# A change to a kernel

A Trainium2 kernel in raw Bass. Each change is traced through the code before it is run; then its result is given, and at the end why.

## The inputs

From the reference program:

~~~python
D_MODEL = 2048
BATCH = 1
SEQ = 256
DEPTH = 1
N_MIXERS = 2
EPS = 1e-6
ML_HEADS = 8
ML_DQK = 128
ML_DV = 256
ML_CHUNK = 64
GATE_CAP = 15.0
SW_HEADS = 32
SW_KV_HEADS = 4
SW_HEAD_DIM = 64
SW_WINDOW = 128
SW_BLOCK = 128
D_FF = 5632
CONV_WIDTH = 3
kernel_name = "hybrid_mlstm_swa_convffn_adaln"
_drawn_inputs = setup_inputs
def setup_inputs(seed: int = 0) -> dict:
    key = jax.random.key(seed)
    ks = jax.random.split(key, 24)
    D, F = D_MODEL, D_FF
    H = ML_HEADS
    ml_in = 2 * H * ML_DQK + 2 * H * ML_DV + 2 * H
    sw_in = (SW_HEADS + 2 * SW_KV_HEADS) * SW_HEAD_DIM
    def nrm(k, shape, scale):
        return jax.random.normal(k, shape, jnp.float32) * scale
    f_bias = jnp.linspace(3.0, 6.0, H, dtype=jnp.float32)
    gate_bias = jnp.concatenate([nrm(ks[4], (H,), 0.1), f_bias + nrm(ks[5], (H,), 0.1)])
    return {
        "x": nrm(ks[0], (BATCH, SEQ, D), 1.0),
        "c": nrm(ks[1], (BATCH, D), 1.0),
        "l0_w_mod": nrm(ks[2], (D, 6 * D), 0.5 * D ** -0.5),
        "l0_b_mod": nrm(ks[3], (6 * D,), 0.01),
        "l0_w_in": nrm(ks[6], (D, ml_in), D ** -0.5),
        "l0_gate_bias": gate_bias,
        "l0_h_norm": 1.0 + nrm(ks[7], (H * ML_DV,), 0.02),
        "l0_w_out": nrm(ks[8], (H * ML_DV, D), (H * ML_DV) ** -0.5),
        "l0_w_up": nrm(ks[9], (D, 2 * F), D ** -0.5),
        "l0_conv_w": nrm(ks[10], (CONV_WIDTH, 2 * F), CONV_WIDTH ** -0.5),
        "l0_conv_b": nrm(ks[11], (2 * F,), 0.01),
        "l0_w_down": nrm(ks[12], (F, D), F ** -0.5),
        "l1_w_mod": nrm(ks[13], (D, 6 * D), 0.5 * D ** -0.5),
        "l1_b_mod": nrm(ks[14], (6 * D,), 0.01),
        "l1_w_qkv": nrm(ks[15], (D, sw_in), D ** -0.5),
        "l1_q_norm": 1.0 + nrm(ks[16], (SW_HEAD_DIM,), 0.02),
        "l1_k_norm": 1.0 + nrm(ks[17], (SW_HEAD_DIM,), 0.02),
        "l1_sinks": nrm(ks[18], (SW_HEADS,), 1.0),
        "l1_w_out": nrm(ks[19], (SW_HEADS * SW_HEAD_DIM, D), (SW_HEADS * SW_HEAD_DIM) ** -0.5),
        "l1_w_up": nrm(ks[20], (D, 2 * F), D ** -0.5),
        "l1_conv_w": nrm(ks[21], (CONV_WIDTH, 2 * F), CONV_WIDTH ** -0.5),
        "l1_conv_b": nrm(ks[22], (2 * F,), 0.01),
        "l1_w_down": nrm(ks[23], (F, D), F ** -0.5),
    }
def setup_inputs(seed=0):
    import zlib
    import numpy as np
    out = dict(_drawn_inputs(seed))
    spreads = {}
    factors = {'l0_b_mod': 4.938, 'l0_h_norm': 78.974, 'l0_conv_b': 87.613}
    for name, (base, spread) in spreads.items():
        noise = np.random.default_rng([zlib.crc32(name.encode()), seed]).standard_normal(out[name].shape)
        drawn = base * np.exp(spread * noise) if base else spread * noise
        out[name] = __import__('jax').numpy.asarray(drawn.astype(out[name].dtype))
    for name, factor in factors.items():
        out[name] = (out[name] * factor).astype(out[name].dtype)
    return out
~~~

## The kernel

This version passes the check below. Parts that the changes do not touch are left out, as marked.

~~~python
import concourse.bass as bass
from concourse import mybir
from contextlib import ExitStack
def hybrid_mlstm_convffn_adaln_kernel(nc, x_d, c_d, w_mod, b_mod, w_in, gate_bias, h_norm, w_out,
                                      w_up, conv_w, conv_b, w_down, out_d):
    f32 = mybir.dt.float32
    f32r = mybir.dt.float32r
    ALU = mybir.AluOpType
    ACT = mybir.ActivationFunctionType
    ds = bass.ds
    P = 128
    SEQ, D = x_d.shape[1], x_d.shape[2]
    TB = SEQ // P
    KT = D // P
    H = gate_bias.shape[0] // 2
    DV = h_norm.shape[0] // H
    DK = (w_in.shape[1] - 2 * H * DV - 2 * H) // (2 * H)
    F = w_down.shape[0]
    FT = F // P
    COL_K, COL_V, COL_O, COL_G = H * DK, 2 * H * DK, 2 * H * DK + H * DV, 2 * H * DK + 2 * H * DV
    EPS, GATE_CAP = 1e-6, 15.0
    QUARTER = 512
# ... lines 23 to 25 left out
    K_FIRST = 6
    PAIRS = (K_FIRST // 2, (KT - K_FIRST) // 2)
    PASS = ([("V", j) for j in range(4)] + [("O", j) for j in range(4)]
# ... lines 29 to 31 left out
    STRIPS = len(PASS[0])
    V_PASS1 = STRIPS * PAIRS[0]
    V_VO = V_PASS1 + 4 * PAIRS[1]
    V_OUT = V_PASS1 + STRIPS * PAIRS[1]
# ... lines 36 to 50 left out
    SUMS_AT = (7, 11)
# ... lines 52 to 61 stand in the diff
    assert len(MOD_SLOT) == 3 * KT
    MOD_WIDE = 2 * KT
# ... lines 64 to 79 stand in the diff
            return ctx.enter_context(nc.semaphore(name))
        KB = 1024
        BASE = (nc.sbuf_base + 63) // 64 * 64
        def place(name, shape, offset, dt=f32):
            return nc.alloc_sbuf_tensor_at(name, shape, dt, offset=BASE + offset)
        raw = place("raw", [P, 4, UNIT], 0)
# ... lines 86 to 93 stand in the diff
        g_bc = place("g_bc", [P, D], 96 * KB)
        m_bc = [place(f"m_bc{h}", [P, SEQ], ROW_KB[h] * KB) for h in range(H)]
        x = place("x", [P, TB, D], 104 * KB)
        hm = place("hm", [P, KT, 2, SEQ], 120 * KB, f32r)
        hm_hi, hm_lo = hm[:, :, 0, :], hm[:, :, 1, :]
        hm_full = place("hm_full", [P, KT, 2, SEQ], 120 * KB)
        xnT = hm_full[:, :, 1, :]
# ... lines 101 to 138 left out
        ident = place("ident", [P, P], tail)
# ... lines 140 to 146 stand in the diff
        c_wide = place("c_wide", [P, KT // 4 + 1, P], V_END)
# ... lines 148 to 151 left out
        cT = place("cT", [P, KT], tail + 6144)
        hnT = place("hnT", [P, KT], tail + 6208)
        cvT = place("cvT", [P, 4 * 2 * FT], tail + 6272)
        scale_p = place("scale_p", [P, KT], tail + 7680)
        shift_p = place("shift_p", [P, KT], tail + 7744)
# ... lines 157 to 160 left out
        ps = ctx.enter_context(nc.psum_tensor("ps", [P, 8, 512], f32))
# ... lines 162 to 169 left out
        pool_step = sem("pool_step")
# ... lines 171 to 177 stand in the diff
        raw_done = sem("raw_done")
        w_hi_made = sem("w_hi_made")
        half_done = sem("half_done")
# ... lines 181 to 187 left out
        colsum_done = sem("colsum_done")
# ... lines 189 to 192 left out
        sc_made = sem("sc_made")
# ... lines 194 to 197 left out
        xT_ready = sem("xT_ready")
        xT_copied = sem("xT_copied")
# ... lines 200 to 203 left out
        hm_hi_made, hm_scaled, hm_made = sem("hm_hi_made"), sem("hm_scaled"), sem("hm_made")
# ... lines 205 to 215 left out
        rows_summed, rows_copied = sem("rows_summed"), sem("rows_copied")
# ... lines 217 to 234 left out
        SUM_BANK = (3, 0)
# ... lines 236 to 239 left out
        def mod_place(k):
# ... lines 241 to 250 left out
            return mod_raw[:, s, :], mod_in[s], K_THREE // 2 + turn + 1
        def raw_half(v):
# ... lines 253 to 269 stand in the diff
            behind = n == 1 and k >= 2
            c0 = (k - 2 if behind else k) * WIDE[n]
            return ps[:, SUM_BANK[n] + int(behind), c0:c0 + WIDE[n]]
# ... lines 273 to 285 left out
        def wait_from_1(engine, semaphore, count):
            if count > 0:
                engine.wait_ge(semaphore, count)
# ... lines 289 to 296 left out
        def _(sp):
# ... lines 298 to 322 left out
            def wait_m0(i):
                added, summed = m0_added(i)
                sp.wait_ge(m0_used, added)
                sp.wait_ge(m0_summed, summed)
            def load_m0(i):
# ... lines 328 to 330 left out
                if i == 15:
                    for j in range(2):
                        sp.dma_start(m0[:, i % 8, j * M0_COLS:(j + 1) * M0_COLS],
                                     w_mod[rows + j * P:rows + (j + 1) * P,
                                           MOD_ORDER[n]:MOD_ORDER[n] + M0_COLS])\
                          .then_inc(m0_last if j else m0_in[i % 8], 16)
                    return
# ... lines 338 to 360 stand in the diff
                    sp.wait_ge(raw_done, RAW0 + vh - 6 + 1)
                sp.dma_start(raw_half(vh)
                             .rearrange("p (k n) -> p k n", k=2),
                             w_in[2 * kp * P:2 * (kp + 1) * P, col:col + QUARTER]
                             .rearrange("(k p) n -> p k n", p=P)).then_inc(half_in[vh % 8], 16)
# ... lines 366 to 373 stand in the diff
                load(U_UP[n] + r, a_src(w_up, col), KT, plus)
            for t in range(TB):
# ... lines 376 to 391 stand in the diff
                load_due_mods(V_OUT + 2 * r)
                load_due_mods(V_OUT + 2 * r + 1)
                if r == 10:
                    sp.wait_ge(hT_ready, H)
                    for t in range(TB):
                        sp.dma_start(x[:, t, :], x_d[0, t * P:(t + 1) * P, :]).then_inc(x_in[t], 16)
# ... lines 398 to 445 left out
        def _(pool):
# ... lines 447 to 460 left out
            def clear_acc(n):
                nc.gpsimd.memset(acc[:, n % 2, :], 0.0).then_inc(acc_cleared, 1)
                pool.wait_ge(acc_cleared, n + 1)
                col = MOD_ORDER[n]
                pool.dma_start(acc[0:1, n % 2, :], b_mod[col:col + D].rearrange("(a n) -> a n", a=1))\
                    .then_inc(acc_ready[n % 2], 16)
            pool.wait_ge(sq_made, TB)
# ... lines 468 to 480 stand in the diff
                    hi = wg[:, n, j, :].rearrange("p (k h) -> p k h", h=H)
                    lo = wg[:, n, 2 + j, :].rearrange("p (k h) -> p k h", h=H)
# ... lines 483 to 488 stand in the diff
# ... lines 489 to 523 left out
            def add_y(i):
                for t in range(TB):
                    pool.wait_ge(y_scaled, 4 + 2 * i + t + 1)
                    part = x[:, t, ds(i * QUARTER, QUARTER)]
                    nc.gpsimd.tensor_tensor(part, part, y_tmp[:, t, :], ALU.add).then_inc(x_added, 1)
            for t in range(TB):
                pool.wait_ge(x_in[t], 32)
# ... lines 531 to 537 stand in the diff
            for n, tiles in enumerate(CHUNKS):
                with pool.Fori(0, tiles // 2) as i:
                    for k in range(2):
                        pair = F_TILE[n] + k
                        part = ds((2 * i + k) * SEQ, SEQ)
# ... lines 543 to 556 left out
        def _(act):
            def split_hi(v, plus=0):
                if v >= 2 * N_UNITS:
                    return
                if v < V_OUT:
                    act.wait_ge(half_in[v % 8], 16 * (v // 8 + 1))
                elif v % 2 == 0:
                    act.wait_ge(raw_in[v // 2 % 4], 16 * ((v - V_OUT) // 8 + 1) + 2 * plus)
                if v >= 2 * U_LAST:
                    act.wait_ge(raw_gated, 2 * (v - 2 * U_LAST) + 2)
                nc.scalar.activation(w_hi[:, v % 4, :], raw_half(v), ACT.Copy).then_inc(w_hi_made, 1)
# ... lines 568 to 573 left out
            def slot_hi(p):
                wait_from_1(act, half_done, p)
                split_hi(p + 3)
# ... lines 577 to 585 left out
            def normalise(n):
                act.wait_ge(rstd_made, n + 1)
                for t in range(TB):
                    nc.scalar.activation(xn0[:, t, :], x[:, t, :], ACT.Copy,
                                         scale=rstd[:, t:t + 1]).then_inc(xn_made, 1)
            def copy_xT0():
                for g in range(KT // 2):
                    act.wait_ge(xT_ready, g + 1)
                    nc.scalar.activation(xnT[:, 2 * g:2 * g + 2, :],
                                         ps[:, 4 + g % 4, :].rearrange("p (k t) -> p k t", k=2),
                                         ACT.Copy).then_inc(xT_copied, 1)
            def modulate_hi(n, first, last):
                for k in range(first, last):
# ... lines 599 to 604 stand in the diff
# ... lines 605 to 610 left out
            nc.scalar.activation(cT[:], ps[:, 0, 0:KT], ACT.Copy).then_inc(params_made, 1)
# ... lines 612 to 621 left out
            nc.scalar.activation(hnT[:], ps[:, 1, 0:KT], ACT.Copy).then_inc(params_made, 1)
            copy_xT0()
            def scale_shift(n, count, src, out, plus_one):
                act.wait_ge(colsum_done, count)
                if plus_one:
                    nc.scalar.activation(out, src, ACT.Copy, bias=1.0).then_inc(sc_made, 1)
                else:
# ... lines 629 to 643 stand in the diff
                             .then_inc(evac0, 1)
            def seed_strip(m):
                if m == STRIPS:
                    act.wait_ge(evac0, 2 * (STRIPS - 1))
                elif m == STRIPS + 1:
                    act.wait_ge(evac0, 2 * STRIPS)
# ... lines 650 to 654 left out
            def take_strip(m):
                for b in range(2):
                    nc.scalar.activation(strip_sums(1, m)[b], bank_heads(1, m, b), ACT.Copy)\
                             .then_inc(evac1, 1)
                if m + 2 < 2 * STRIPS:
                    seed_strip(m + 2)
# ... lines 661 to 690 left out
            def copy_kqT(s):
# ... lines 692 to 694 left out
                for b in range(2):
# ... lines 696 to 744 stand in the diff
                nc.scalar.activation(g_rows[n][:], ps[:, bank, :], ACT.Copy).then_inc(g_copied, 1)
# ... lines 746 to 807 left out
            for f in range(33):
# ... lines 809 to 814 left out
# ... lines 815 to 831 stand in the diff
                if f in (20, 23, 29):
                    take_z((20, 23, 29).index(f))
# ... lines 834 to 840 left out
            for k in range(KT):
                act.wait_ge(t_made, k + 1)
                nc.scalar.activation(hm_hi[:, k, :], xnT[:, k, :], ACT.Identity,
                                     bias=shift_p[:, k:k + 1]).then_inc(hm_hi_made, 1)
# ... lines 845 to 854 stand in the diff
            def take_y(n, q):
                if n:
                    act.wait_ge(y_seeded, 2 * (4 * (n - 1) + q) + 2)
                for t in range(TB):
                    nc.scalar.activation(y_acc[:, t, q * QUARTER:(q + 1) * QUARTER],
                                         ps[:, 2 * (q % 2) + t, :], ACT.Copy).then_inc(y_taken, 1)
# ... lines 861 to 946 left out
        def _(dve):
# ... lines 948 to 973 left out
            def add_m0(i):
# ... lines 975 to 978 left out
                part = acc[:, n, 0:M0_COLS]
                for j in m0_adds(i):
                    if i == 15 and j == 1:
                        dve.wait_ge(m0_last, 16)
                    wait_from_1(dve, m0_used, m0_added(i - 1)[0] + m0_adds(i).index(j))
# ... lines 984 to 995 stand in the diff
                for k in range(first, last):
                    dve.wait_ge(hm_hi_made, n * KT + k + 1)
                    nc.vector.tensor_scalar(xnT[:, k, :], xnT[:, k, :], scale_p[:, k:k + 1],
# ... lines 999 to 1007 stand in the diff
# ... lines 1008 to 1014 left out
            for j in range(KT // 4 + 1):
                rt = min(4 * j, KT - 2)
                nc.vector.tensor_scalar(c_wide[:, j, :], ones[:], cT[:, rt:rt + 1], None,
                                        ALU.mult).then_inc(c_wide_made, 1)
# ... lines 1019 to 1021 left out
# ... lines 1022 to 1028 stand in the diff
                if k == 0:
                    split_lo(0)
                dve.wait_ge(hm_scaled, k + 1)
                dve.wait_ge(hm_hi_made, k + 1)
                nc.vector.tensor_tensor(hm_lo[:, k, :], hm_first[:, k, :], hm_hi[:, k, :].bitcast(f32),
                                        ALU.subtract).then_inc(hm_made, 1)
            split_lo(1)
# ... lines 1036 to 1050 stand in the diff
                    nc.vector.tensor_tensor(g_sum[:], g_sum[:], ps[0:G_ROWS, 2, SEQ:2 * SEQ], ALU.add)\
# ... lines 1052 to 1055 left out
                if e == -1:
# ... lines 1057 to 1067 left out
                    dve.wait_ge(m_made, 1)
# ... lines 1069 to 1078 stand in the diff
                h = head_at(e, E_SCORES + 2)
# ... lines 1080 to 1195 left out
            def normalise(k):
                dve.wait_ge(z_made, k + 1)
                nc.vector.tensor_tensor(xnT[:, k, :], xnT[:, k, :], ps[:, 0, 0:SEQ], ALU.mult)\
# ... lines 1199 to 1211 stand in the diff
                if k >= 2:
# ... lines 1213 to 1282 left out
        def _(pe):
# ... lines 1284 to 1341 left out
            def first_in_half():
                bank = strip_banks(0)
                for part in range(3):
# ... lines 1345 to 1348 left out
                    for k in range(2):
# ... lines 1350 to 1354 left out
                        for t in range(TB):
                            rows = (hm_lo if part == 2 else hm_hi)[:, k, t * P:(t + 1) * P]
                            last = mm(ps[:, bank + t, :], rows, weights, start=(part == 0 and k == 0),
                                      stop=False, skip_group_check=True)
                last.then_inc(half_done, 1)
            def in_half(vh):
# ... lines 1361 to 1367 stand in the diff
                        pe.wait_ge(seeded, 2 * (m - STRIPS + 1))
# ... lines 1369 to 1383 stand in the diff
                        mm(out, s_hi, hi, start=(k == 0), stop=False, skip_group_check=True)
                        mm(out, s_hi, lo, start=False, stop=False, skip_group_check=True)
# ... lines 1386 to 1388 left out
                    if m % STRIPS == 0:
                        pe.wait_ge(hm_made, k + 1)
# ... lines 1391 to 1410 left out
            def tiled_sums(n, bank, starts, width):
                for j, c0 in enumerate(starts):
                    last = mm(ps[32 * j:32 * (j + 1), bank, 0:width], ones[:, 0:32],
                              acc[:, n % 2, c0:c0 + width], start=True, stop=True)
                return last
            def turn_rows(s, bank, width):
                pe.wait_ge(rows_copied, s + 1)
                for b in range(width // P):
# ... lines 1419 to 1429 stand in the diff
            def transpose_x0():
                pe.wait_ge(xn_made, TB)
                pe.wait_ge(params_made, 2)
                for g in range(KT // 2):
                    wait_from_1(pe, xT_copied, g - 3)
# ... lines 1435 to 1446 left out
            nc.tensor.transpose(ps[:, 1, 0:KT], hn_rows[:], ident[0:KT, 0:KT]).then_inc(params_T, 1)
# ... lines 1448 to 1454 stand in the diff
                              skip_group_check=True)
# ... lines 1456 to 1462 stand in the diff
                    if n == 1 and k == 1:
                        last.then_inc(pair_summed, 1)
                last.then_inc(colsum_done, 1)
# ... lines 1466 to 1479 left out
            def gate_sums(k0):
                if k0 == 0:
                    pe.wait_ge(wg_made, 8)
                    pe.wait_ge(hm_made, KT)
                    pe.wait_ge(params_made, 2)
                for k in range(k0, k0 + 2):
                    c0 = k // 4 * 4 * F_ROW0 + k % 4 * H
                    both = hm[:, k, :, :].rearrange("p a t -> p (a t)")
                    last = mm(ps[0:2 * F_ROW0 + G_ROWS, 2, :],
                              wg_cols[:, c0:c0 + 2 * F_ROW0 + G_ROWS], both,
                              start=(k == 0), stop=(k == KT - 1))
                if k0 == KT - 2:
                    last.then_inc(g_ready, 1)
# ... lines 1493 to 1515 stand in the diff
                            last = mm(ps[:, 3, c0:c0 + H], row[:, t * P:(t + 1) * P], ident[0:H, 0:H],
# ... lines 1517 to 1576 left out
            for r in range(16):
# ... lines 1578 to 1587 left out
                for half in range(2):
# ... lines 1589 to 1592 left out
                    if r == 4 and half == 0:
                        pe.wait_ge(mod_done, 2 + 2 * KT)
# ... lines 1595 to 1603 stand in the diff
# ... lines 1604 to 1637 left out
            def unit_half(c, r, k0):
# ... lines 1639 to 1644 left out
                last.then_inc(half_done, 1)
            act_hi3 = act_hi[:].rearrange("p (k t) -> p k t", k=16)
            act_lo3 = act_lo[:].rearrange("p (k t) -> p k t", k=16)
# ... lines 1648 to 1654 stand in the diff
            unit_half(7, 3, KT // 2)
            pe.wait_ge(up_made, 1)
            for n, tiles in enumerate(CHUNKS):
# ... lines 1658 to 1660 left out
                groups = tiles // 4
# ... lines 1662 to 1698 left out
~~~

## The check

Each version is built for the chip and then run in the instruction-level simulator with its race detector on. The run must end, and the outputs must be finite and agree with the reference within bounds. A version can fail by a data race, a semaphore race, a deadlock, NaN or inf, wrong values, a read of memory that it has not written, or a refusal by the build. The simulator fills memory that was never written with NaN and refuses most reads of bytes that still belong to an earlier tile.

## Change 1, to the kernel above

~~~diff
--- before.py
+++ after.py
@@ -52,10 +52,20 @@
     FIRST_HALVES = [2 * r for r in range(4)] + [2 * r + 1 for r in range(4)]
     C_SH1, C_SC1, C_G1, C_SH2, C_SC2, C_G2 = (D * n for n in range(6))
     MOD_ORDER = [C_SC1, C_SH1, C_G1, C_SC2, C_SH2, C_G2]
-    M0_COLS, M1_COLS = K_FIRST * P, (KT - K_FIRST) * P
-    WIDE = (85, 128)
+    K_RAMP, K_MORE = 4, 12
+    M0_COLS, MB_COLS = K_RAMP * P, (K_FIRST - K_RAMP) * P
+    M1_COLS = ((K_MORE - K_FIRST) * P, (KT - K_MORE) * P)
+    M1_FROM = (K_FIRST, K_MORE)
+    M1_GROUPS = ((3, 2 * P), (4, P))
+    M1_TILES = 4 * KT
+    WIDE = (P, P)
+    ORDER = [(m, kp) for m in range(3) for kp in range(2)] + [(m, 2) for m in range(3)] \
+        + [(m, kp) for m in range(3, STRIPS) for kp in range(PAIRS[0])] \
+        + [(STRIPS + m, 3 + kp) for m in range(2) for kp in range(3)] \
+        + [(STRIPS + m, 6 + kp) for m in range(2) for kp in range(2)] \
+        + [(m, kp) for m in range(STRIPS + 2, 2 * STRIPS) for kp in range(3, 8)]
     MODS_ALONE = 2 * KT
-    MOD_SLOT = [V_PASS1 + p for p in (5, 7, 8, 10, 12, 13, 15, 17, 18)] \
+    MOD_SLOT = [V_PASS1 + p for p in (8, 9, 10, 11, 12, 13, 15, 17, 18)] \
         + [V_VO + e for e in (0, 1, 3, 4, 6, 8, 9, 11, 13, 14, 16, 18, 19, 21, 23, 24, 26, 28, 29, 31, 33, 34,
                               36, 38)] \
         + [V_OUT + f for f in (2, 4, 5, 7, 9, 10, 12, 13, 15, 17, 19, 21, 23, 26, 28)]
@@ -64,16 +74,22 @@
     WIDE_LOADS = KT // 4
     V_SIX, K_THREE = 48, 6
     MOD_USES = K_THREE // 2 + (MOD_WIDE - K_THREE + 1) // 3
-    MOD_LOAD = [V_PASS1 + 5, V_PASS1 + 6] + [max(V_PASS1 + 6, p + 11) for p in MOD_SLOT[:K_THREE]] \
+    MOD_LOAD = [V_PASS1 + 9, V_PASS1 + 9] + [max(V_PASS1 + 9, p + 11) for p in MOD_SLOT[:K_THREE]] \
         + [V_SIX + 7] + [p + 10 for p in MOD_SLOT[K_THREE:MOD_WIDE - 3]] \
         + [p + 11 for p in MOD_SLOT[MOD_WIDE - 2:MOD_WIDE]] \
         + [V_OUT + 11, V_OUT + 11] + [max(V_OUT + 11, p + 11) for p in MOD_SLOT[MOD_WIDE:-4]]
     E_SCORES, E_PV, E_HT, E_HEAD = 6, 10, 14, 5
     E_GSUM = 14
-    GROUP = 3 * P
-    GATES_AT = [V_PASS1 + 7 + n for n in range(KT // 2)]
+    GROUP = 2 * P
+    ROW_WIDTH = (2 * P, 2 * P, P, P, QUARTER)
+    ROWS_SUMMED = (18, 31, V_PASS1, V_PASS1 + 5)
+    ROWS_TURNED = (20, 32, V_PASS1 + 2, V_PASS1 + 5)
+    ROWS_COPIED = (19, 32, V_PASS1 + 1, V_PASS1 + 6)
+    SCALES_TAKEN = (21, 33, V_PASS1 + 3, V_PASS1 + 6)
+    MODULATED = (34, 35, V_PASS1, V_PASS1 + 6, V_PASS1 + 7)
+    GATES_AT = [V_PASS1 + n for n in (10, 10, 11, 12, 12, 13, 14, 14)]
     ROW_KB = (96, 97, 98, 99, 100, 102, 111, 112)
-    KQ_TURN = [PAIRS[1] * (s + 1) + 1 for s in range(4)]
+    KQ_TURN = [9] + [PAIRS[1] * (s + 1) + 1 for s in range(1, 4)]
     KQ_COPY = [r + 2 for r in KQ_TURN]
     with ExitStack() as ctx:
         def sem(name):
@@ -86,8 +102,8 @@
         mod_third = place("mod_third", [P, UNIT], 24 * KB)
         mod_raw = place("mod_raw", [P, 2, UNIT], 32 * KB)
         m0 = place("m0", [P, 8, 2 * M0_COLS], 0)
-        m1 = [place(f"m1_{s}", [P, M1_COLS], (104 if s < 3 else 32) * KB + 4 * M1_COLS * (s % 3))
-              for s in range(6)]
+        m1 = [place(f"m1_{s}", [P, M1_COLS[0]], 104 * KB + 4 * M1_COLS[0] * s) for s in range(5)]
+        m0b = place("m0b", [P, 4, 4 * MB_COLS], 152 * KB)
         w_hi = place("w_hi", [P, 4, HALF], 48 * KB, f32r)
         w_lo = place("w_lo", [P, 4, HALF], 64 * KB, f32r)
         acc = place("acc", [P, 2, D], 80 * KB)
@@ -140,7 +156,7 @@
         ones = place("ones", [P, P], tail + 512)
         wg = place("wg", [P, 4, 4, 4 * H], tail + 2 * KB, f32r)
         first_rows = place("first_rows", [P, GROUP], tail + 2 * KB)
-        sum_rows = [first_rows, first_rows, place("sc2_rows", [P, QUARTER], 189 * KB)]
+        sum_rows = [first_rows] * 4 + [place("sc2_rows", [P, QUARTER], 189 * KB)]
         g_rows = [place("g1_rows", [P, QUARTER], 116 * KB), place("g2_rows", [P, QUARTER], 32 * KB)]
         hm_first = place("hm_first", [P, 2, SEQ], tail + 2 * KB)
         still = place("still", [P, 2 * P], tail + KB)
@@ -171,7 +187,9 @@
         m0_in = [sem(f"m0_in{s}") for s in range(8)]
         m0_last = sem("m0_last")
         m0_used, m0_summed = sem("m0_used"), sem("m0_summed")
-        m1_in = [sem(f"m1_in{s}") for s in range(6)]
+        m0b_in = [sem(f"m0b_in{s}") for s in range(4)]
+        m0b_used = sem("m0b_used")
+        m1_in = [sem(f"m1_in{s}") for s in range(5)]
         m1_used = sem("m1_used")
         half_in = [sem(f"half_in{s}") for s in range(8)]
         raw_in = [sem(f"raw_in{s}") for s in range(4)]
@@ -253,17 +271,22 @@
             s = (v - V_SIX) % 6 if V_SIX <= v < V_OUT else v % 8
             return raw[:, s // 2, (s % 2) * HALF:(s % 2 + 1) * HALF]
         def strip_of(vh):
-            n = int(vh >= V_PASS1)
-            m, kp = divmod(vh - n * V_PASS1, PAIRS[n])
-            return n, n * STRIPS + m, n * PAIRS[0] + kp
+            m, kp = ORDER[vh]
+            return int(vh >= V_PASS1), m, kp
+        def m1_due(p):
+            if p <= 30:
+                return max(0, min(2 * KT, 4 * (p - 5) // 3))
+            return min(M1_TILES, 2 * KT + 3 * (p - 30))
+        def m1_ahead(vh):
+            return min(M1_TILES, (10 * (vh - 6)) // 7 if vh <= 28 else 2 * KT + (15 * (vh - 28)) // 7)
         def last_parts(q, t):
             return [(0, SEQ), (SEQ, QUARTER)] if (q, t) == (3, 1) else [(0, QUARTER)]
         def strip_banks(m):
-            return 4 + 2 * (m % 2)
+            return 2 if m == 2 else 4 + 2 * (m % 2)
         def first_sums(n):
             if n == 0:
-                return ps[:, SUM_BANK[0], 0:K_FIRST * WIDE[0]].rearrange("p (k c) -> p k c", c=WIDE[0])[:, :, 0]
-            return ps[:, SUM_BANK[1] + 1, :].rearrange("p (k c) -> p k c", c=WIDE[1])[:, 0:K_FIRST - 2, 0]
+                return ps[:, SUM_BANK[0], 0:K_RAMP * WIDE[0]].rearrange("p (k c) -> p k c", c=WIDE[0])[:, :, 0]
+            return ps[:, SUM_BANK[1] + 1, :].rearrange("p (k c) -> p k c", c=WIDE[1])[:, 0:K_RAMP - 2, 0]
         def shift_pair():
             return ps[:, SUM_BANK[1], 0:2 * WIDE[1]].rearrange("p (k c) -> p k c", c=WIDE[1])[:, :, 0]
         def first_sum(n, k):
@@ -338,23 +361,31 @@
                 sp.dma_start(m0[:, i % 8, :].rearrange("p (j n) -> p j n", j=2),
                              w_mod[rows:rows + 2 * P, MOD_ORDER[n]:MOD_ORDER[n] + M0_COLS]
                              .rearrange("(j p) n -> p j n", p=P)).then_inc(m0_in[i % 8], 16)
+            def load_m0b(i):
+                n, rows = i // 4, 4 * (i % 4) * P
+                if i < 4:
+                    sp.wait_ge(xT_ready, KT // 2)
+                else:
+                    sp.wait_ge(m0b_used, 4 * (i - 3))
+                col = MOD_ORDER[n] + M0_COLS
+                sp.dma_start(m0b[:, i % 4, :].rearrange("p (j n) -> p j n", j=4),
+                             w_mod[rows:rows + 4 * P, col:col + MB_COLS].rearrange("(j p) n -> p j n", p=P))\
+                  .then_inc(m0b_in[i % 4], 16)
             def load_m1(i):
-                n, rows = i // KT, (i % KT) * P
-                if i < 3:
+                b, n, rows = i // (2 * KT), i // KT % 2, (i % KT) * P
+                if i < 5:
                     sp.wait_ge(xn_made, TB)
-                elif i < 6:
-                    wait_m0((14, 14, 15)[i - 3])
                 else:
-                    sp.wait_ge(m1_used, i - 5)
-                col = MOD_ORDER[n] + M0_COLS
-                sp.dma_start(m1[i % 6][:], w_mod[rows:rows + P, col:col + M1_COLS])\
-                  .then_inc(m1_in[i % 6], 16)
+                    sp.wait_ge(m1_used, i - 4)
+                col = MOD_ORDER[n] + M1_FROM[b] * P
+                sp.dma_start(m1[i % 5][:, 0:M1_COLS[b]], w_mod[rows:rows + P, col:col + M1_COLS[b]])\
+                  .then_inc(m1_in[i % 5], 16)
             def load_half(vh):
                 n, m, kp = strip_of(vh)
                 kind, j = PASS[n][m - n * STRIPS]
                 col = STRIP_COL[kind] + QUARTER * j
                 if vh < 8:
-                    wait_m0((8, 9, 9, 10, 11, 11, 12, 13)[vh])
+                    wait_m0(8 + vh)
                 elif vh < V_SIX + 6:
                     sp.wait_ge(raw_done, RAW0 + vh - 8 + 1)
                 else:
@@ -366,8 +397,6 @@
             def load_due_mods(vh):
                 for k in range(3 * KT):
                     if MOD_LOAD[k] == vh:
-                        if k < 2:
-                            sp.wait_ge(m1_used, 2 * KT)
                         load_mod(MODS_ALONE + k, k % KT, MOD_ORDER[2 + k // KT])
             def load_up(n, i, r, plus=0):
                 col = 2 * P * i + P * (F_TILE[n] + r // 2) + (F if r % 2 else 0)
@@ -376,16 +405,15 @@
                 sp.dma_start(x[:, t, :], x_d[0, t * P:(t + 1) * P, :]).then_inc(x_in[t], 16)
             for i in range(16):
                 load_m0(i)
-            for vh in range(6):
+            load_half(0)
+            for vh in range(1, 9):
                 load_half(vh)
-            for i in range(2 * KT - 2):
-                load_m1(i)
-                load_half(6 + i)
-            for i in range(2 * KT - 2, 2 * KT):
-                load_m1(i)
-            for i in range(2 * KT - 2, 2 * KT):
-                load_half(6 + i)
-            for vh in range(6 + 2 * KT, V_OUT):
+                load_m0b(vh - 1)
+            issued = 0
+            for vh in range(9, V_OUT):
+                while issued < m1_ahead(vh):
+                    load_m1(issued)
+                    issued += 1
                 load_due_mods(vh)
                 load_half(vh)
             for r in range(16):
@@ -468,13 +496,12 @@
             nc.gpsimd.tensor_scalar(ms, ss, 1.0 / D, EPS, ALU.mult, ALU.add).then_inc(ms_made, 1)
             pool.wait_ge(ms_made, 1)
             nc.gpsimd.tensor_tensor(rstd, ms, minus_half, ALU.pow).then_inc(rstd_made, 1)
-            pool.wait_ge(colsum_done, 3)
-            clear_acc(2)
-            pool.wait_ge(colsum_done, 4)
-            clear_acc(3)
             pool.dma_start(wg_raw[:], w_in[:, COL_G:COL_G + 2 * H].rearrange("(k p) n -> p k n", p=P))\
                 .then_inc(wg_in, 16)
             pool.wait_ge(wg_in, 16)
+            pool.wait_ge(colsum_done, 6)
+            clear_acc(2)
+            pool.wait_ge(colsum_done, 7)
             for n in range(4):
                 for j in range(2):
                     src = wg_raw[:, 4 * n:4 * n + 4, j * H:(j + 1) * H]
@@ -483,6 +510,7 @@
                     nc.gpsimd.tensor_copy(hi, src).then_inc(wg_hi_made, 1)
                     pool.wait_ge(wg_hi_made, 2 * n + j + 1)
                     nc.gpsimd.tensor_tensor(lo, src, hi.bitcast(f32), ALU.subtract).then_inc(wg_made, 1)
+            clear_acc(3)
             def mask(h):
                 pool.wait_ge(exp_made, 2 * h + 2)
                 own = weights[:].rearrange("p (b t) -> p b t", b=3)[:, 0:3:2, :]
@@ -531,7 +559,7 @@
             nc.gpsimd.memset(ss_quarter[:, :, 4], EPS).then_inc(eps_set, 1)
             with pool.Fori(0, 3) as i:
                 add_y(i)
-            pool.wait_ge(colsum_done, 5)
+            pool.wait_ge(colsum_done, 8)
             clear_acc(5)
             pool.wait_ge(ss_summed, 1)
             nc.gpsimd.tensor_tensor(rstd, ms, minus_half, ALU.pow).then_inc(rstd_made, 1)
@@ -599,6 +627,11 @@
                     nc.scalar.activation(hm_hi[:, k, :], xnT[:, k, :], ACT.Identity,
                                          bias=shift_p[:, k:k + 1], scale=scale_p[:, k:k + 1])\
                              .then_inc(hm_hi_made, 1)
+            def modulate_full(first, last):
+                for k in range(first, last):
+                    nc.scalar.activation(xnT[:, k, :], xnT[:, k, :], ACT.Identity,
+                                         bias=shift_p[:, k:k + 1], scale=scale_p[:, k:k + 1])\
+                             .then_inc(hm_scaled, 1)
             nc.scalar.preload_act_table(ACT.Silu)
             act.dma_start(c_rows[:], c_d[0, :].rearrange("(k p) -> k p", p=P)).then_inc(c_in, 16)
             act.dma_start(hn_rows[:], h_norm.rearrange("(k p) -> k p", p=P)).then_inc(hn_in, 16)
@@ -629,15 +662,16 @@
                     nc.scalar.activation(out, src, ACT.Copy).then_inc(sc_made, 1)
             def copy_rows(s, bank):
                 act.wait_ge(rows_summed, s + 1)
-                nc.scalar.activation(sum_rows[s][:], ps[:, bank, 0:(GROUP, GROUP, QUARTER)[s]], ACT.Copy)\
+                nc.scalar.activation(sum_rows[s][:, 0:ROW_WIDTH[s]], ps[:, bank, 0:ROW_WIDTH[s]], ACT.Copy)\
                          .then_inc(rows_copied, 1)
             def turned(bank, width, groups):
                 return ps[:, bank, :].rearrange("p (b j r) -> p j b r", j=4, r=32)[:, 0:groups, 0:width // P, 0]
-            def later_scale_shift(n, count, bank, out, plus_one):
-                last_tile = 2 * P + 3 * 32
-                scale_shift(n, count, ps[:, bank, last_tile:last_tile + 1], out[:, KT - 1:KT], plus_one)
-                scale_shift(n, count, turned(bank, GROUP, 3),
-                            out[:, K_FIRST:KT - 1].rearrange("p (j b) -> p j b", j=3), plus_one)
+            def later_scale_shift(s):
+                (groups, width), first, n = M1_GROUPS[s // 2], M1_FROM[s // 2], s % 2
+                out = (scale_p, shift_p)[n]
+                scale_shift(n, 4 + s, turned(1, width, groups),
+                            out[:, first:first + groups * width // P].rearrange("p (j b) -> p j b", j=groups),
+                            n == 0)
             def store_strip(m):
                 for b in range(2):
                     nc.scalar.activation(strip_sums(0, m)[b], bank_heads(0, m, b), ACT.Copy)\
@@ -696,49 +730,59 @@
                     nc.scalar.activation(kq[:, f + 2 * b:f + 2 * b + 2, :],
                                          ps[:, b, :].rearrange("p (f t) -> p f t", f=2), ACT.Copy)\
                              .then_inc(kqT_copied, 1)
-            scale_shift(0, 1, first_sums(0), scale_p[:, 0:K_FIRST], True)
+            scale_shift(0, 1, first_sums(0), scale_p[:, 0:K_RAMP], True)
             split_hi(0)
             act.wait_ge(sc_made, 1)
             act.wait_ge(pair_taken, 1)
-            act.wait_ge(xT_copied, K_FIRST // 2)
-            for g in range(K_FIRST // 2):
+            act.wait_ge(xT_copied, K_RAMP // 2)
+            for g in range(K_RAMP // 2):
                 modulate_hi(0, 2 * g, 2 * g + 2)
                 if g == 0:
-                    scale_shift(1, 2, first_sums(1), shift_p[:, 2:K_FIRST], False)
+                    scale_shift(1, 2, first_sums(1), shift_p[:, 2:K_RAMP], False)
                     act.wait_ge(sc_made, 2)
-                if g < 2:
-                    split_hi(g + 1)
+                split_hi(g + 1)
             act.wait_ge(xT_copied, KT // 2)
+            def modulate_later(k):
+                modulate_hi(0, k, k + 2)
+                modulate_full(k, k + 2)
+            def scales_and_shifts(p):
+                if p == K_FIRST:
+                    for n, out in ((0, scale_p), (1, shift_p)):
+                        scale_shift(n, 3, ps[:, n, 0:2 * P].rearrange("p (k c) -> p k c", c=P)[:, :, 0],
+                                    out[:, K_RAMP:K_FIRST], n == 0)
+                    act.wait_ge(sc_made, 4)
+                    modulate_hi(0, K_RAMP, K_FIRST)
+                if p in ROWS_COPIED:
+                    copy_rows(ROWS_COPIED.index(p), 0)
+                if p in SCALES_TAKEN:
+                    later_scale_shift(SCALES_TAKEN.index(p))
+                if p in MODULATED:
+                    act.wait_ge(sc_made, 6 if p < SCALES_TAKEN[3] else 8)
+                    modulate_later(K_FIRST + 2 * MODULATED.index(p))
             for p in range(V_PASS1):
                 wait_from_1(act, half_done, p)
+                scales_and_shifts(p)
                 if p == V_PASS1 - PAIRS[0]:
                     store_strip(STRIPS - 2)
                     seed_strip(STRIPS)
                 split_hi(p + 3)
-                if p and p % PAIRS[0] == 0 and p < V_PASS1 - PAIRS[0]:
+                if 7 <= p < 10:
+                    store_strip(p - 7)
+                elif p > 9 and p % PAIRS[0] == 0 and p < V_PASS1 - PAIRS[0]:
                     store_strip(p // PAIRS[0] - 1)
-                if p == 25:
-                    act.wait_ge(hm_made, 2)
-                    copy_rows(0, SUM_BANK[0])
-                if p == 28:
-                    later_scale_shift(0, 3, 2, scale_p, True)
-                if p == V_PASS1 - 1:
-                    copy_rows(1, SUM_BANK[1])
-                    later_scale_shift(1, 4, 1, shift_p, False)
-                    act.wait_ge(sc_made, 6)
-                    modulate_hi(0, K_FIRST, K_FIRST + 4)
             for p in range(V_PASS1, V_VO):
-                slot_hi(p)
+                wait_from_1(act, half_done, p)
+                scales_and_shifts(p)
+                split_hi(p + 3)
                 if p == V_PASS1:
                     store_strip(STRIPS - 1)
                     seed_strip(STRIPS + 1)
-                elif (p - V_PASS1) % PAIRS[1] == 0:
+                elif p == V_PASS1 + 8:
+                    take_strip(STRIPS)
+                elif p > V_PASS1 + 8 and (p - V_PASS1) % PAIRS[1] == 0:
                     take_strip(STRIPS + (p - V_PASS1) // PAIRS[1] - 1)
                 if p - V_PASS1 in KQ_COPY:
                     copy_kqT(KQ_COPY.index(p - V_PASS1))
-                k = K_FIRST + 4 + 2 * (p - V_PASS1)
-                if k < KT:
-                    modulate_hi(0, k, k + 2)
                 gates(p - V_VO)
             def copy_gate(n, bank):
                 act.wait_ge(g_summed, n + 1)
@@ -815,17 +859,17 @@
                 if f == 32:
                     squares(3, 1)
                     take_z(3)
-                    scale_shift(4, 7, ps[:, 1, 0:SUMS_AT[1]], shift_p[:, 0:SUMS_AT[1]], False)
-                    act.wait_ge(sc_made, 8)
+                    scale_shift(4, 10, ps[:, 1, 0:SUMS_AT[1]], shift_p[:, 0:SUMS_AT[1]], False)
+                    act.wait_ge(sc_made, 10)
                 if f == 0:
                     take_strip(2 * STRIPS - 1)
                 attend(V_OUT + f - V_VO)
                 if f == 13:
-                    scale_shift(3, 5, turned(1, QUARTER, 4), scale_p[:].rearrange("p (j b) -> p j b", j=4), True)
-                    act.wait_ge(sc_made, 7)
+                    scale_shift(3, 8, turned(1, QUARTER, 4), scale_p[:].rearrange("p (j b) -> p j b", j=4), True)
+                    act.wait_ge(sc_made, 9)
                 if f == 9:
                     act.wait_ge(scores_made, H)
-                    copy_rows(2, 1)
+                    copy_rows(4, 1)
                 if f in (17, 19, 27):
                     for t in range(TB):
                         squares((17, 19, 27).index(f), t)
@@ -845,10 +889,10 @@
                 if k in (8, 9):
                     first_hi(k - 4)
                 if k == 7:
-                    scale_shift(4, 8, ps[:, 7, 0:KT - SUMS_AT[1]], shift_p[:, SUMS_AT[1]:KT], False)
+                    scale_shift(4, 11, ps[:, 7, 0:KT - SUMS_AT[1]], shift_p[:, SUMS_AT[1]:KT], False)
                     act.wait_ge(params_T, 3)
                     nc.scalar.activation(cvT[:], ps[:, 6, 0:4 * 2 * FT], ACT.Copy).then_inc(params_made, 1)
-                    act.wait_ge(sc_made, 9)
+                    act.wait_ge(sc_made, 11)
                     act.wait_ge(params_made, 3)
             first_hi(6)
             first_hi(7)
@@ -984,12 +1028,22 @@
                     nc.vector.scalar_tensor_tensor(out=part, in0=m0[:, i % 8, j * M0_COLS:(j + 1) * M0_COLS],
                                                    scalar=cT[:, rt + j:rt + j + 1], in1=part,
                                                    op0=ALU.mult, op1=ALU.add).then_inc(m0_used, 1)
+            def add_m0b(i):
+                n = i // 4
+                part = acc[:, n, M0_COLS:M0_COLS + MB_COLS]
+                dve.wait_ge(m0b_in[i % 4], 16 * (n + 1))
+                for j in range(4):
+                    rt = 4 * (i % 4) + j
+                    wait_from_1(dve, m0b_used, 4 * i + j)
+                    nc.vector.scalar_tensor_tensor(out=part, in0=m0b[:, i % 4, j * MB_COLS:(j + 1) * MB_COLS],
+                                                   scalar=cT[:, rt:rt + 1], in1=part,
+                                                   op0=ALU.mult, op1=ALU.add).then_inc(m0b_used, 1)
             def add_m1(i):
-                n = i // KT
-                dve.wait_ge(m1_in[i % 6], 16 * (i // 6 + 1))
+                b, n = i // (2 * KT), i // KT % 2
+                dve.wait_ge(m1_in[i % 5], 16 * (i // 5 + 1))
                 wait_from_1(dve, m1_used, i)
-                part = acc[:, n, M0_COLS:D]
-                nc.vector.scalar_tensor_tensor(out=part, in0=m1[i % 6][:],
+                part = acc[:, n, M1_FROM[b] * P:M1_FROM[b] * P + M1_COLS[b]]
+                nc.vector.scalar_tensor_tensor(out=part, in0=m1[i % 5][:, 0:M1_COLS[b]],
                                                scalar=cT[:, i % KT:i % KT + 1], in1=part,
                                                op0=ALU.mult, op1=ALU.add).then_inc(m1_used, 1)
             def modulate_lo(n, first, last):
@@ -999,9 +1053,10 @@
                                             shift_p[:, k:k + 1], ALU.mult, ALU.add)\
                              .then_inc(hm_scaled, 1)
                     dve.wait_ge(hm_scaled, n * KT + k + 1)
-                    nc.vector.tensor_tensor(hm_lo[:, k, :], xnT[:, k, :],
-                                            hm_hi[:, k, :].bitcast(f32), ALU.subtract)\
-                             .then_inc(hm_made, 1)
+                    low_part(k)
+            def low_part(k):
+                nc.vector.tensor_tensor(hm_lo[:, k, :], xnT[:, k, :], hm_hi[:, k, :].bitcast(f32), ALU.subtract)\
+                         .then_inc(hm_made, 1)
             for n in range(2):
                 nc.vector.memset(acc[:, n, :], 0.0).then_inc(acc_cleared, 1)
             nc.vector.memset(gate_b15, 0.0).then_inc(gb_scaled, 1)
@@ -1022,7 +1077,7 @@
             nc.vector.tensor_copy(shift_p[:, 0:2], shift_pair()).then_inc(pair_taken, 1)
             dve.wait_ge(sc_made, 1)
             dve.wait_ge(pair_taken, 1)
-            dve.wait_ge(xT_copied, K_FIRST // 2)
+            dve.wait_ge(xT_copied, K_RAMP // 2)
             for k in range(2):
                 nc.vector.tensor_scalar(hm_first[:, k, :], xnT[:, k, :], scale_p[:, k:k + 1],
                                         shift_p[:, k:k + 1], ALU.mult, ALU.add).then_inc(hm_scaled, 1)
@@ -1036,15 +1091,24 @@
             dve.wait_ge(sc_made, 2)
             modulate_lo(0, 2, 4)
             split_lo(2)
-            modulate_lo(0, 4, K_FIRST)
             dve.wait_ge(xT_copied, KT // 2)
+            def adds_and_low_parts(p):
+                if p == K_FIRST:
+                    dve.wait_ge(sc_made, 4)
+                    modulate_lo(0, K_RAMP, K_FIRST)
+                if p in MODULATED:
+                    k = K_FIRST + 2 * MODULATED.index(p)
+                    for j in range(2):
+                        dve.wait_ge(hm_scaled, k + j + 1)
+                        low_part(k + j)
             for p in range(V_PASS1):
+                adds_and_low_parts(p)
                 split_lo(p + 3)
-                if 1 <= p <= 2 * KT:
-                    add_m1(p - 1)
-                if p == V_PASS1 - 1:
-                    dve.wait_ge(sc_made, 6)
-                    modulate_lo(0, K_FIRST, K_FIRST + 4)
+                for i in range(8):
+                    if (0, 0, 1, 2, 2, 3, 3, 4)[i] == p:
+                        add_m0b(i)
+                for i in range(m1_due(p - 1), m1_due(p)):
+                    add_m1(i)
             def gates(e):
                 if e == -4:
                     dve.wait_ge(g_low, 1)
@@ -1069,10 +1133,10 @@
                     nc.vector.tensor_tensor(neg_m[:], neg_b[:], m_row[:], ALU.subtract)\
                              .then_inc(nm_made, 1)
             for p in range(V_PASS1, V_VO):
+                adds_and_low_parts(p)
                 split_lo(p + 3)
-                k = K_FIRST + 4 + 2 * (p - V_PASS1)
-                if k < KT:
-                    modulate_lo(0, k, k + 2)
+                for i in range(m1_due(p - 1), m1_due(p)):
+                    add_m1(i)
                 gates(p - V_VO)
                 add_due_mods(p)
             def attend(e):
@@ -1199,13 +1263,13 @@
                          .then_inc(t_made, 1)
             def shift_lo(k):
                 if k == SUMS_AT[1]:
-                    dve.wait_ge(sc_made, 9)
+                    dve.wait_ge(sc_made, 11)
                 dve.wait_ge(hm_hi_made, KT + k + 1)
                 nc.vector.scalar_tensor_tensor(out=hm_lo[:, k, :], in0=xnT[:, k, :],
                                                scalar=shift_p[:, k:k + 1], in1=hm_hi[:, k, :].bitcast(f32),
                                                op0=ALU.add, op1=ALU.subtract).then_inc(hm_made, 1)
             dve.wait_ge(rstd_row, 1)
-            dve.wait_ge(sc_made, 8)
+            dve.wait_ge(sc_made, 10)
             for k in range(KT + 2):
                 if k < KT:
                     normalise(k)
@@ -1361,7 +1425,7 @@
                 n, m, kp = strip_of(vh)
                 bank = strip_banks(m)
                 first, final = (0, 2 * PAIRS[0] - 1) if n == 0 else (2 * PAIRS[0], KT - 1)
-                if 2 * kp == first and m >= 2:
+                if 2 * kp == first and m >= 3:
                     if n == 0:
                         pe.wait_ge(evac0, 2 * (m - 1))
                     else:
@@ -1369,15 +1433,11 @@
                 pe.wait_ge(raw_done, RAW0 + vh + 1)
                 for i in range(2):
                     k = 2 * kp + i
-                    if vh == V_PASS1 - 1 and i == 1:
-                        later_sums(1)
                     if m % STRIPS == 0:
                         pe.wait_ge(hm_hi_made, k + 1)
                     hi = w_hi[:, vh % 4, i * QUARTER:(i + 1) * QUARTER]
                     lo = w_lo[:, vh % 4, i * QUARTER:(i + 1) * QUARTER]
                     for t in range(TB):
-                        if vh == V_PASS1 - 1 and (i, t) == (1, 1):
-                            turn_rows(1, 1, GROUP)
                         out = ps[:, bank + t, :]
                         s_hi = hm_hi[:, k, t * P:(t + 1) * P]
                         s_lo = hm_lo[:, k, t * P:(t + 1) * P]
@@ -1419,11 +1479,27 @@
                     last = nc.tensor.transpose(ps[:, bank, b * P:(b + 1) * P],
                                                sum_rows[s][:, b * P:(b + 1) * P], ident[:])
                 last.then_inc(colsum_done, 1)
-            def later_sums(n):
-                pe.wait_ge(m1_used, (n + 1) * KT)
-                pe.wait_ge(sc_made, 2)
-                tiled_sums(n, SUM_BANK[n], [k * P for k in (K_FIRST, K_FIRST + 3, K_FIRST + 6, KT - 3)],
-                           GROUP).then_inc(rows_summed, 1)
+            def later_sums(s):
+                (groups, width), first = M1_GROUPS[s // 2], M1_FROM[s // 2]
+                pe.wait_ge(m1_used, (s + 1) * KT)
+                pe.wait_ge(sc_made, 4 + s)
+                tiled_sums(s % 2, 0, [first * P + width * min(j, groups - 1) for j in range(4)], width)\
+                    .then_inc(rows_summed, 1)
+            def ramp_sums():
+                pe.wait_ge(m0b_used, 2 * KT)
+                for n in range(2):
+                    for k in range(2):
+                        c0 = M0_COLS + k * P
+                        last = mm(ps[:, n, k * P:(k + 1) * P], acc[:, n, c0:c0 + P], ones[:], start=True, stop=True)
+                last.then_inc(colsum_done, 1)
+            def sums_behind(p):
+                if p == K_FIRST - 1:
+                    ramp_sums()
+                if p in ROWS_SUMMED:
+                    later_sums(ROWS_SUMMED.index(p))
+                if p in ROWS_TURNED:
+                    s = ROWS_TURNED.index(p)
+                    turn_rows(s, 1, ROW_WIDTH[s])
             def keep_clock(n, bank):
                 for _ in range(n):
                     mm(ps[:, bank, 0:2 * P], still[:, 0:P], still[:], start=True, stop=True)
@@ -1448,7 +1524,7 @@
             def sum_m0(i):
                 n, rt = i // 8, 2 * (i % 8)
                 pe.wait_ge(m0_in[i % 8], 16 * (n + 1))
-                for k in range(K_FIRST):
+                for k in range(K_RAMP):
                     last = mm(first_sum(n, k), m0[:, i % 8, k * P:(k + 1) * P],
                               c_wide[:, (rt + 2) // 4, 0:WIDE[n]],
                               start=(rt == 0 and k in ((0,), (0, 2))[n]), stop=False,
@@ -1456,7 +1532,7 @@
                 last.then_inc(m0_summed, 1)
             def add_first_sums(n):
                 pe.wait_ge(m0_used, m0_added(8 * n + 7)[0])
-                for k in range(K_FIRST):
+                for k in range(K_RAMP):
                     last = mm(first_sum(n, k),
                               acc[:, n % 2, k * P:(k + 1) * P], ones[:, 0:WIDE[n]], start=False, stop=True,
                               skip_group_check=True)
@@ -1493,23 +1569,22 @@
             wg_cols = wg[:].rearrange("p n a c -> p (n a c)")
             for p in range(V_PASS1):
                 first_in_half() if p == 0 else in_half(p)
-                if p == 24:
-                    later_sums(0)
-                elif p == 26:
-                    turn_rows(0, 2, GROUP)
+                sums_behind(p)
             for p in range(V_PASS1, V_VO):
                 in_half(p)
+                sums_behind(p)
                 if p - V_PASS1 in KQ_TURN:
                     if p - V_PASS1 == KQ_TURN[0]:
-                        pe.wait_ge(sc_made, 6)
+                        pe.wait_ge(sc_made, 8)
                     transpose_kq(KQ_TURN.index(p - V_PASS1))
-                if p in GATES_AT:
-                    gate_sums(2 * GATES_AT.index(p))
+                for n, place_of in enumerate(GATES_AT):
+                    if place_of == p:
+                        gate_sums(2 * n)
             def attend(e):
                 if e == 2:
                     pe.wait_ge(em_made, 1)
                     pe.wait_ge(a_made, 1)
-                    pe.wait_ge(sc_made, 6)
+                    pe.wait_ge(sc_made, 8)
                     for j, row in ((0, a_row), (1, em_row)):
                         for t in range(TB):
                             c0 = (2 * j + t) * H
@@ -1595,9 +1670,9 @@
                         pe.wait_ge(probs_made, H)
                         tiled_sums(3, 1, [j * QUARTER for j in range(4)], QUARTER).then_inc(rows_summed, 1)
                     elif r == 5 and half == 0:
-                        turn_rows(2, 1, QUARTER)
+                        turn_rows(4, 1, QUARTER)
             pe.wait_ge(mod_done, 2 + 3 * KT)
-            pe.wait_ge(sc_made, 7)
+            pe.wait_ge(sc_made, 9)
             wide_sums(4, 1, 0, 0, SUMS_AT[0])
             transpose_quarter(3)
             wide_sums(4, 1, SUMS_AT[0], *SUMS_AT)
@@ -1648,7 +1723,7 @@
             two_units(0, 0)
             pe.wait_ge(params_made, 3)
             unit_half(2, 2, 0)
-            pe.wait_ge(sc_made, 9)
+            pe.wait_ge(sc_made, 11)
             unit_half(3, 3, 0)
             two_units(4, KT // 2)
             unit_half(6, 2, KT // 2)
~~~

### Trace

**Step 1. The diff in order.**
- Constants: `K_RAMP` 4, `K_MORE` 12, `MB_COLS` 256, `M0_COLS` 512, `M1_COLS` (768, 512), `ORDER`, later `MOD_SLOT` and `MOD_LOAD`, and the tables `ROWS_*`, `SCALES_TAKEN`, `MODULATED`.
- Buffers: `m1` becomes five slots at 104 KB, `m0b` takes 16 KB at 152 KB, `first_rows` shrinks to 256 columns, `sum_rows` has five entries.
- Semaphores: new `m0b_in`, `m0b_used`; `m1_in` shrinks to five.
- Helpers: `strip_of` reads `ORDER`; `m1_due` and `m1_ahead` are new; strip 2 gets banks 2 and 3.
- SP: `load_m0b`, two-part `load_m1`, and a queue led by `m1_ahead`.
- Pool: the `wg_raw` DMA comes earlier, `clear_acc(2)` and `clear_acc(3)` later.
- ACT: `modulate_full`, `scales_and_shifts`, renumbered counts. DVE: `add_m0b`, `add_m1` by `m1_due`, `low_part`.
- PE: `ramp_sums`, `later_sums(s)`, `sums_behind`, shifted waits.

**Step 2. Strip order and banks.** `PAIRS` is (3, 5). `STRIPS` is 12 (the `PASS` lines are partly left out; the widths give 4 V, 4 O, 2 K, 2 Q). `ORDER` has 6+3+27 = 36 entries, then 6+4+50 = 60, so `V_PASS1` is 36 and `V_OUT` 96. Strip 2 starts at half 4 in bank 3, where `first_sums(0)` was read. PE reaches half 4 only after a wait on `hm_hi_made`, which ACT raises after its `act.wait_ge(sc_made, 1)`. Strips 0, 1, 2 end at halves 6, 7, 8, and `store_strip(p - 7)` runs at p = 7, 8, 9 behind `half_done` 7, 8, 9. Strip 3 in banks 6 and 7 waits for `evac0` 4, which strips 0 and 1 supply. The order holds.

**Step 3. `m0` against `raw`.** Each `m0` slot is 2·512·4 = 4096 bytes and coincides with one half slot. `wait_m0(8 + vh)` covers the last use of slot `vh`. Good.

**Step 4. `m0b`.** Could DVE starve? SP loads i = 0..3 behind `xT_ready` 8, and i = 4..7 behind `m0b_used` 4, 8, 12, 16. DVE adds i = 0, 1 at p = 0; 2 at p = 1; 3, 4 at p = 2; 5, 6 at p = 3; 7 at p = 4. The load of i = 7 needs i = 3 done (p = 2), and the preceding `load_half(8)` needs only half 0 split. The count reaches 32 and `ramp_sums` at p = 5 proceeds. `store_strip(0)` needs `half_done` 7, behind `ramp_sums` on PE, so it cannot overtake these reads. The other tenants at 152 KB stand in left-out lines.

**Step 5. Counts.** `colsum_done` runs 1, 2, 3 (ramp), 4 to 7 (four turns), 8, then 10 and 11 where 7 and 8 stood: a shift of 3. `sc_made` reaches 4 at p = 6, 8 after the four later groups, then 9, 10, 11: a shift of 2. `rows_copied` reaches 5 for `turn_rows(4)`. These agree.

**Step 6. The removed `act.wait_ge(hm_made, 2)`.** `first_rows` shares bytes with `hm_first`. `copy_rows(0)` waits for `rows_summed`, PE raises that after `pe.wait_ge(m1_used, (s + 1) * KT)`, and DVE adds those after it has read `hm_first`. The order survives transitively.

**Step 7. The `m1` ring.** Can SP block on a slot that DVE frees only after a half SP has not yet issued? SP runs

`while issued < m1_ahead(vh): load_m1(issued)`

and only then `load_half(vh)`. From i = 5 on, `load_m1` has `sp.wait_ge(m1_used, i - 4)`. DVE runs `split_lo(p + 3)` and only then `add_m1` for `range(m1_due(p - 1), m1_due(p))`. While SP stands before half vh, DVE can complete at most trip p = vh − 4. The requirement is therefore `m1_due(vh - 4) >= m1_ahead(vh) - 5`.

First trips:
- vh = 9: ahead 4; the first five loads do not wait on `m1_used`.
- vh = 10: ahead 5, likewise.
- vh = 11: ahead 7, needs 2; `m1_due(7)` = 8//3 = 2. Holds.
- vh = 13: ahead 10, needs 5; `m1_due(9)` = 16//3 = 5. Holds exactly.

Middle trips:
- vh = 16: ahead 14, needs 9; `m1_due(12)` = 28//3 = 9.
- vh = 18: ahead 17, needs 12; `m1_due(14)` = 12.
- vh = 19: ahead 130//7 = 18, needs 13; `m1_due(15)` = 40//3 = 13. Holds with nothing spare.
- vh = 20: ahead 140//7 = 20, needs 15; `m1_due(16)` = 44//3 = 14. Short by one.

**Step 8. Following vh = 20.** With 18 loads issued, SP must issue 18 and 19 before half 20. `load_m1(18)` waits for `m1_used` 14, which DVE reaches at p = 16. `load_m1(19)` goes to slot 4, held by i = 14, and waits for 15. The add of i = 14 belongs to `range(m1_due(16), m1_due(17))` = 14, 15, so to trip p = 17. That trip first runs `split_lo(20)`.

Could `split_lo(20)` run without half 20? Its body is left out, but it makes the low part of half 20, which needs that half and its high part. The printed `split_hi(20)` on ACT waits `half_in[20 % 8]` ≥ 16·(20//8 + 1) = 48; slot 4's third load is half 20, unissued. VectorE's queue is FIFO by the Trainium skill, so `add_m1(14)` cannot pass the blocked split.

Could another writer raise `m1_used`? Only `add_m1` is printed doing so. The cycle is SP on `m1_used` 15, DVE on half 20, half 20 on SP. No timing opens it, because every trip count is fixed.

**Step 9. Why the earlier form does not carry over.** It issued one `m1` per half and added one per trip, with several loads of slack. Here the lead grows by 10/7 per half and the adds by 4/3 per trip over five slots, so the gap must close. It recurs at vh = 27: ahead 30 needs 25, `m1_due(23)` = 24.

**Step 10. Remaining places.** The tail modulation keeps its order: ACT raises `hm_scaled` from 7 on only after `half_done` 34, behind DVE's six. `MOD_LOAD` at 45 and 55 to 60 leaves the adds at 44 to 49 reachable, since each DVE trip has already split a half three ahead. `wg` is written after `colsum_done` 7, when `first_rows` is finished. The address of `wg_raw` is left out, so its earlier DMA cannot be judged.

**Step 11. Weighing.** The halt at half 20 follows from printed counts on every schedule, and it comes before anything in the second pass. No earlier race or bad value was found. The forecast is a hang, with SP waiting for `m1_used` to reach 15 while it stands at 14.

Verdict before the run: it deadlocks (chance of passing: 4 in 100).

### Result

The version deadlocked.

~~~text
DeadlockException: Deadlock detected!
simulate(): machine quiescent with 8 timeline(s) still parked — deadlock:
  Core 0: ACT waits for SP, SP waits for DVE, DVE waits for ACT.
  The program has branches, so an instruction said to be still to come may never run.
  Core 0: ACT is stuck at I-1514 (Activation, kernel.py:595): half_in4 (Sem138) is 32 and must be >= 48. SP I-271 (DMACopy, kernel.py:393) would add 16, but comes 1 instruction after I-269, where SP is stuck; 9 more instructions would add to it.
  Core 0: SP is stuck at I-269 (DMACopy, kernel.py:381): m1_used (Sem133) is 14 and must be >= 15. DVE I-3196 (TensorScalarPtr, kernel.py:1046) would add 1, but comes 2 instructions after I-3193, where DVE is stuck; 49 more instructions would add to it.
  Core 0: DVE is stuck at I-3193 (TensorTensor, kernel.py:996): w_hi_made (Sem147) is 20 and must be >= 21. ACT I-1514 (Activation, kernel.py:595) would add 1, but ACT is stuck at it; 227 more instructions would add to it.
  Core 0: PE is stuck at I-5152 (EventSemaphore, just before kernel.py:1473): m1_used (Sem133) is 14 and must be >= 16. DVE I-3196 (TensorScalarPtr, kernel.py:1046) would add 1, but comes 2 instructions after I-3193, where DVE is stuck; 49 more instructions would add to it.
  Core 0: PL is stuck at I-1091 (Memset, kernel.py:490): colsum_done (Sem163) is 3 and must be >= 6. PE I-5185 (Matmult, kernel.py:1479) would add 1, but comes 30 instructions after I-5152, where PE is stuck; 7 more instructions would add to it.
~~~

## Trying a fix

Steps 7 and 8 found this. SP at line 381 is `load_m1(19)`, waiting for `m1_used` 15 at 14; ACT is `split_hi(20)`, waiting for `half_in4` 48; DVE waits for `w_hi_made` 21 in `split_lo(20)`. The lead must never exceed the adds of trip vh - 4 plus five slots.

~~~diff
--- before.py
+++ after.py
@@ -279,5 +279,6 @@
             return min(M1_TILES, 2 * KT + 3 * (p - 30))
         def m1_ahead(vh):
-            return min(M1_TILES, (10 * (vh - 6)) // 7 if vh <= 28 else 2 * KT + (15 * (vh - 28)) // 7)
+            planned = (10 * (vh - 6)) // 7 if vh <= 28 else 2 * KT + (15 * (vh - 28)) // 7
+            return min(M1_TILES, planned, m1_due(vh - 4) + 5)
         def last_parts(q, t):
             return [(0, SEQ), (SEQ, QUARTER)] if (q, t) == (3, 1) else [(0, QUARTER)]
~~~

Every load before half vh now waits only for adds in trips up to vh - 4, whose last split is half vh - 1. This also closes vh = 27. The lead still reaches 64 at vh = 43, since `m1_due(39)` is 59. Counts, rings and banks are unchanged. The second pass has not yet been run, and the left-out addresses of `wg_raw` and the tenants near 104 and 152 KB may hide a race. Chance of passing: 70 in 100.

The patched version passed the check.

The run confirms that the cycle is gone and that the second pass ends with outputs within bounds; the patched version was not run on a chip. The patch cures the fault. It gives up only the lead beyond five slots, at halves such as 20, 23 and 27, and keeps the rest of the change. The doubts about left-out addresses near 104 and 152 KB and of `wg_raw` did not show as faults in this run.

## Why change 1 failed

The rule, from SP's queue order and DVE's `split_lo(p + 3)` before its adds, is `m1_due(vh - 4) >= m1_ahead(vh) - 5`. Before the change, at halves 12 to 35, the load ahead of half `vh` needed vh - 11 adds and DVE could have made vh - 4, so seven were spare.

A chip would hang too (not run): these are real semaphore waits, and the Trainium skill's debugging page lists an unsatisfiable set of waits as a cause of hangs.

The trace in hindsight. The forecast was right, by the true cause. Step 7 decided it: it compares what DVE can have added with what SP demands, and finds equality at half 19 and a shortfall of one at half 20. Step 8 closes the ring. Both hold when recounted. The first shortfall after half 20 is already at half 23 (19 needed, 18 made), before the one that step 9 gives at half 27.

Step 8 rested on the left-out body of `split_lo`; the message settles it, since DVE waits there for the high part of half 20. Step 2 inferred the partly left-out `PASS` from the widths of the inputs. Step 4's other tenants at 152 KB and step 10's address of `wg_raw` stayed open; the patched version, which keeps both, passed.

To carry over. When one queue issues both a ring buffer's refills and the data its consumer must take before freeing a slot, check at every trip that the frees demanded do not exceed those the consumer can reach with the data already issued. Two schedules of different slope, here 10/7 and 4/3, must be tested past the first trips.
